# A change to a kernel

A Trainium2 kernel in raw Bass. Each change is traced through the code before it is run; then its result is given, and at the end why.

## The inputs

From the reference program:

~~~python
D_MODEL = 2048
BATCH = 1
SEQ = 256
DEPTH = 2
N_A = (DEPTH + 1) // 2
N_B = DEPTH - N_A
D_RNN = D_MODEL
LRU_BLOCK = 256
N_BLK = D_RNN // LRU_BLOCK
CONV_W = 4
LRU_C = 8.0
N_HEADS = D_MODEL // 128
NOPE_D = 128
ROPE_D = 64
QK_D = NOPE_D + ROPE_D
V_D = 128
Q_LORA = 512
KV_LORA = 512
ROPE_THETA = 10000.0
Q_BLOCK = 128
D_FF = ((8 * D_MODEL // 3 + 255) // 256) * 256
NORM_EPS = 1e-6
kernel_name = "yoco_rglru_mla_hybrid"
_drawn_inputs = setup_inputs
def setup_inputs(seed: int = 0) -> dict:
    key = jax.random.key(seed)
    ks = jax.random.split(key, 32)
    f32 = jnp.float32
    def w(k, shape, fan_in):
        return jax.random.normal(k, shape, f32) * (fan_in ** -0.5)
    def gain(k, shape):
        return 1.0 + 0.02 * jax.random.normal(k, shape, f32)
    def bias(k, shape):
        return 0.02 * jax.random.normal(k, shape, f32)
    x = jax.random.normal(ks[0], (BATCH, SEQ, D_MODEL), f32)
    offset = jax.random.randint(ks[1], (BATCH, 1), 0, 1024, dtype=jnp.int32)
    positions = offset + jnp.arange(SEQ, dtype=jnp.int32)[None, :]
    u = jax.random.uniform(ks[2], (N_A, D_RNN), f32, minval=0.9, maxval=0.999)
    a0 = u ** (1.0 / LRU_C)
    lru_lambda = jnp.log(a0) - jnp.log1p(-a0)
    return {
        "x": x,
        "positions": positions,
        "norm_mix": gain(ks[3], (DEPTH, D_MODEL)),
        "norm_ffn": gain(ks[4], (DEPTH, D_MODEL)),
        "lru_w_in": w(ks[5], (N_A, D_MODEL, 2 * D_RNN), D_MODEL),
        "lru_b_in": bias(ks[6], (N_A, 2 * D_RNN)),
        "lru_conv_w": w(ks[7], (N_A, CONV_W, D_RNN), CONV_W),
        "lru_conv_b": bias(ks[8], (N_A, D_RNN)),
        "lru_w_gate": w(ks[9], (N_A, N_BLK, LRU_BLOCK, 2 * LRU_BLOCK), LRU_BLOCK),
        "lru_b_gate": bias(ks[10], (N_A, N_BLK, 2 * LRU_BLOCK)),
        "lru_lambda": lru_lambda,
        "lru_w_out": w(ks[11], (N_A, D_RNN, D_MODEL), D_RNN),
        "lru_b_out": bias(ks[12], (N_A, D_MODEL)),
        "kv_norm_in": gain(ks[13], (D_MODEL,)),
        "w_dkv": w(ks[14], (D_MODEL, KV_LORA + ROPE_D), D_MODEL),
        "kv_latent_norm": gain(ks[15], (KV_LORA,)),
        "w_ukv": w(ks[16], (KV_LORA, N_HEADS, NOPE_D + V_D), KV_LORA),
        "k_norm": gain(ks[17], (QK_D,)),
        "w_dq": w(ks[18], (N_B, D_MODEL, Q_LORA), D_MODEL),
        "q_latent_norm": gain(ks[19], (N_B, Q_LORA)),
        "w_uq": w(ks[20], (N_B, Q_LORA, N_HEADS, QK_D), Q_LORA),
        "q_norm": gain(ks[21], (N_B, QK_D)),
        "w_o": w(ks[22], (N_B, N_HEADS * V_D, D_MODEL), N_HEADS * V_D),
        "ffn_w_in": w(ks[23], (DEPTH, D_MODEL, 2 * D_FF), D_MODEL),
        "ffn_w_out": w(ks[24], (DEPTH, D_FF, D_MODEL), D_FF),
    }
def setup_inputs(seed=0):
    import zlib
    import numpy as np
    out = dict(_drawn_inputs(seed))
    spreads = {}
    factors = {'norm_mix': 4.633,
     'norm_ffn': 2.833,
     'lru_b_gate': 8.0,
     'kv_norm_in': 8.0,
     'kv_latent_norm': 8.0,
     'k_norm': 8.0,
     'q_latent_norm': 8.0,
     'q_norm': 8.0,
     'lru_b_out': 2.974}
    for name, (base, spread) in spreads.items():
        noise = np.random.default_rng([zlib.crc32(name.encode()), seed]).standard_normal(out[name].shape)
        drawn = base * np.exp(spread * noise) if base else spread * noise
        out[name] = __import__('jax').numpy.asarray(drawn.astype(out[name].dtype))
    for name, factor in factors.items():
        out[name] = (out[name] * factor).astype(out[name].dtype)
    return out
~~~

## The kernel

This version passes the check below. Parts that the changes do not touch are left out, as marked.

~~~python
from contextlib import ExitStack
import numpy as np
import concourse.bass as bass
from concourse import mybir
F32 = mybir.dt.float32
F32R = mybir.dt.float32r
I32 = mybir.dt.int32
ALU = mybir.AluOpType
ACT = mybir.ActivationFunctionType
AX = mybir.AxisListType
P = 128
SEQ = 256
NT = SEQ // P
D = 2048
KT = D // P
FF = 5632
W = 512
KC = 4
FB = FF // W
NB = D // W
HEADS, NOPE, ROPE, QK, VD = 16, 128, 64, 192, 128
PAIRS = HEADS // 2
KV_LORA = Q_LORA = 512
DKV = KV_LORA + ROPE
HALF = DKV // 2
LT = KV_LORA // P
EPS = 1e-6
SCALE = 1.0 / float(np.sqrt(QK))
NEG = -1e30
C_REC = 0
C_GATE = C_REC + 16
C_GEL = C_GATE + 4
C_LOUT = C_GEL + 16
C_UP0 = C_LOUT + 16
C_DOWN0 = C_UP0 + 8 * FB
C_DKV = C_DOWN0 + 4 * FB
C_DQ = C_DKV + 8
C_PAIR = C_DQ + 4
C_WO = C_PAIR + 2 * PAIRS
C_UP1 = C_WO + 16
C_DOWN1 = C_UP1 + 8 * FB
CHUNKS = C_DOWN1 + 4 * FB
DOWN_C = (C_LOUT, C_DOWN0, C_WO, C_DOWN1)
DOWN_G = (4, FB, 4, FB)
DOWN_G0 = (0, 4, 4 + FB, 8 + FB)
HI0 = {"x": 0, "lru": 16, 0: 80, 1: 96, "mix": 112, 2: 128}
LO0 = {"x": 0, 0: 16, 1: 32, "mix": 48, 2: 64}
G_MIX0, G_FFN0, G_KV, G_MIX1, G_FFN1, G_CKV, G_CQ, G_KN, G_QN = 0, 16, 32, 48, 64, 80, 84, 88, 89
ROWS_A = 90
B_IN, CONV_W, CONV_B = 0, 32, 96
ROWS_B = 112
B_GATE, LAM = 0, 32
ROWS_C = 48
def act_slot(g):
    return 4 * g if g < 2 else 8 + 4 * (g % 2)
TWO_PI = (6.28125, float(np.floor((2 * np.pi - 6.28125) * 2 ** 20) / 2 ** 20))
TWO_PI += (float(2 * np.pi - sum(TWO_PI)),)
PI_DOWN = 3.1415925
def build_program(nc, a, out):
    x, positions = a["x"], a["positions"]
    ctx = ExitStack()
    with ctx:
        def sb(name, shape, dt=F32, stack=ctx):
            return stack.enter_context(nc.sbuf_tensor(name, shape, dt))
        def sem(name):
            return ctx.enter_context(nc.semaphore(name))
        h = sb("h", [P, NT, D])
        act_hi = sb("act_hi", [P, KT, SEQ], F32R)
        act_lo = sb("act_lo", [P, KT, SEQ], F32R)
        raw = sb("raw", [P, 4, KC, W])
        w_hi = sb("w_hi", [P, 4, KC, W], F32R)
        w_lo = sb("w_lo", [P, 4, KC, W], F32R)
        gtmp = sb("gtmp", [P, NT, W])
        utmp = sb("utmp", [P, 4, 260])
        ident = sb("ident", [P, P])
        mask = sb("mask", [P, 3 * P])
        cols = sb("cols", [P, 3, P])
        decay = sb("decay", [P, 2, KT])
        stats = sb("stats", [P, 80])
        minus_half = sb("minus_half", [P, 8])
        rope_c = sb("rope_c", [P, 2, NT, ROPE])
        rope_s = sb("rope_s", [P, 2, NT, ROPE])
        with nc.sbuf_tensor("feat", [P, 4 * FB, SEQ], F32) as feat:
            pass
        with ExitStack() as over:
            sb("feat_0_27", [P, 28, SEQ], F32, over)
            rec_split = sb("rec_split", [P, 4, 2, 2, SEQ], F32R, over)
        with ExitStack() as over:
            sb("feat_0_15", [P, 16, SEQ], F32, over)
            v_sb = sb("v_sb", [P, 2, NT, 2, VD], F32, over)
            kn = sb("kn", [P, NT, 2, NOPE], F32, over)
            kr = sb("kr", [P, NT, 2, ROPE], F32, over)
            qn = sb("qn", [P, NT, 2, QK], F32, over)
            qr = sb("qr", [P, NT, 2, ROPE], F32, over)
            rot = sb("rot", [P, NT, 2, ROPE], F32, over)
            kr_all = sb("kr_all", [P, NT, ROPE], F32, over)
            rot_k = sb("rot_k", [P, NT, ROPE], F32, over)
            knT = sb("knT", [P, 2, SEQ], F32, over)
            qnT = sb("qnT", [P, 2, SEQ], F32, over)
            krT = sb("krT", [P, SEQ], F32, over)
            qrT = sb("qrT", [P, 2, SEQ], F32, over)
            pT = sb("pT", [P, 2, 3 * P], F32, over)
        with ExitStack() as over:
            sb("feat_0_19", [P, 20, SEQ], F32, over)
            bout = sb("bout", [P, D], F32, over)
# ... lines 106 to 114 left out
        xn = flat[:, 0:NT * D].rearrange("p (t d) -> p t d", t=NT)
        ckr = flat[:, 0:NT * DKV].rearrange("p (t d) -> p t d", t=NT)
        cq = flat[:, 5 * SEQ:5 * SEQ + NT * Q_LORA].rearrange("p (t d) -> p t d", t=NT)
        gi = gtmp[:, :, :].rearrange("p t w -> p (t w)").rearrange("p (a b) -> p a b", a=4)
        probs = utmp[:, :, :].rearrange("p a b -> p (a b)")[:, 0:2 * 3 * P].rearrange("p (e k) -> p e k", e=2)
        sq = gtmp[:, :, :].rearrange("p t w -> p (t w)")[:, 0:NT * 2 * QK].rearrange("p (t e d) -> p t e d", t=NT, e=2)
        junk = utmp[:, :, :].rearrange("p a b -> p (a b)")[:, 0:2 * W].rearrange("p (t w) -> p t w", t=NT)
        ps = [ctx.enter_context(nc.psum_tensor(f"bank{i}", [P, W], F32)) for i in range(8)]
        SS_X, SS_D, SS_T, RS = 0, 2, 10, 12
        SS_C, RS_C, SS_Q, RS_Q, SS_KR = 20, 22, 24, 26, 28
        SS_K, RS_K, SS_QH, RS_QH = 30, 34, 38, 42
        MX, NMX, PSUMS, RPS = 46, 50, 54, 58
# ... lines 127 to 131 left out
        raw_in = [sem(f"raw_in{s}") for s in range(4)]
        w_hi_done = sem("w_hi_done")
        w_lo_done = sem("w_lo_done")
        chunk_used = sem("chunk_used")
        consts = sem("consts")
        cols_mm = sem("cols_mm")
# ... lines 138 to 218 left out
            yield rows[0:16, 0, :], a["norm_mix"][0].rearrange("(r c) -> r c", c=P)
            yield rows[16:32, 0, :], a["norm_ffn"][0].rearrange("(r c) -> r c", c=P)
            yield rows[32:48, 0, :], a["kv_norm_in"].rearrange("(r c) -> r c", c=P)
            yield rows[48:64, 0, :], a["norm_mix"][1].rearrange("(r c) -> r c", c=P)
            yield rows[64:80, 0, :], a["norm_ffn"][1].rearrange("(r c) -> r c", c=P)
            yield rows[80:84, 0, :], a["kv_latent_norm"].rearrange("(r c) -> r c", c=P)
            yield rows[84:88, 0, :], a["q_latent_norm"][0].rearrange("(r c) -> r c", c=P)
            yield rows[88:89, 0, :], a["k_norm"][0:NOPE].rearrange("(r c) -> r c", c=P)
            yield rows[89:90, 0, :], a["q_norm"][0, 0:NOPE].rearrange("(r c) -> r c", c=P)
            yield rows[0:32, 1, :], a["lru_b_in"][0].rearrange("(r c) -> r c", c=P)
            yield rows[32:96, 1, :], a["lru_conv_w"][0].rearrange("w (r c) -> (w r) c", c=P)
            yield rows[96:112, 1, :], a["lru_conv_b"][0].rearrange("(r c) -> r c", c=P)
            yield rows[0:32, 2, :], a["lru_b_gate"][0].rearrange("n (r c) -> (n r) c", c=P)
            yield rows[32:48, 2, :], a["lru_lambda"][0].rearrange("(r c) -> r c", c=P)
        def rope_loads():
            yield posi[:, :], positions[0].rearrange("(t p) -> p t", p=P)
            yield invf[:, :], a["inv_freq"][0:1, :].broadcast_to([P, 32])
            yield rope_g[:, 0, :], a["k_norm"][NOPE:QK].rearrange("(o d) -> o d", o=1).broadcast_to([P, ROPE])
            yield rope_g[:, 1, :], a["q_norm"][0:1, NOPE:QK].broadcast_to([P, ROPE])
        vec_loads, rope_in_loads = list(vector_loads()), list(rope_loads())
        VEC_ALL, ROPE_ALL = 16 * len(vec_loads), 16 * len(rope_in_loads)
        @block.sync
        def _(sp_):
            for t in range(NT):
                sp_.dma_start(h[:, t, :], x[0, t * P:(t + 1) * P, :]).then_inc(x_in[t], 16)
            def load(m, s, src, dst=None):
                if not (isinstance(m, int) and m == 0):
                    sp_.wait_ge(w_lo_done, 4 * m + s - 3)
                sp_.dma_start(raw[:, s, :, :] if dst is None else dst, src).then_inc(raw_in[s], 16)
            def tile_rows(w, r, c, width=W):
                return w[r:r + KC * P, :].rearrange("(k p) n -> p k n", p=P)[:, :, bass.ds(c, width)]
            w_in = a["lru_w_in"][0]
            for dst, src in vec_loads[:6]:
                sp_.dma_start(dst, src, allow_slow_non_contiguous=True).then_inc(vec_in, 16)
            for s in range(4):
                if s == 1:
                    sp_.wait_ge(vec_in, VEC_ALL)
                load(0, s, tile_rows(w_in, s * KC * P, D))
            with sp_.Fori(1, NB) as j:
                for s in range(4):
                    load(j + C_REC // 4, s, tile_rows(w_in, s * KC * P, j * W + D))
            gate_rows = a["lru_w_gate"][0].rearrange("n d e -> (n d) e")
            for s in range(4):
                load(C_GATE // 4, s, tile_rows(gate_rows, s * KC * P, 0))
            with sp_.Fori(0, NB) as j:
                for s in range(4):
                    load(j + C_GEL // 4, s, tile_rows(w_in, s * KC * P, j * W))
            def down(w, c0, groups):
                by_group = w.rearrange("(g k p) n -> p g k n", k=KC, p=P)
                with sp_.Fori(0, groups) as g:
                    for b in range(NB):
                        src = by_group[:, bass.ds(g, 1), :, b * W:(b + 1) * W]
                        load(g + c0 // 4, b, src.rearrange("p g k n -> p (g k) n"))
            def up(w, c0):
                with sp_.Fori(0, FB) as i:
                    for c in range(8):
                        col = i * W + (c // 4) * FF
                        load(2 * i + (c0 // 4 + c // 4), c % 4, tile_rows(w, (c % 4) * KC * P, col))
            down(a["lru_w_out"][0], C_LOUT, 4)
            up(a["ffn_w_in"][0], C_UP0)
            down(a["ffn_w_out"][0], C_DOWN0, FB)
            for j in range(8):
                src = a["w_dkv"][2 * j * P:(2 * j + 2) * P, :].rearrange("(k p) n -> p k n", p=P)
                dst = raw[:, j % 4, :, :].rearrange("p k n -> p (k n)")[:, 0:2 * DKV]
                load((C_DKV + j) // 4, j % 4, src, dst.rearrange("p (k n) -> p k n", k=2))
            for s in range(4):
                load(C_DQ // 4, s, tile_rows(a["w_dq"][0], s * KC * P, 0))
            w_ukv = a["w_ukv"].rearrange("c h d -> c (h d)")
            w_uq = a["w_uq"][0].rearrange("c h d -> c (h d)")
            with sp_.Fori(0, PAIRS // 2) as i:
                for u in range(2):
                    load(i + C_PAIR // 4, 2 * u, tile_rows(w_ukv, 0, i * (2 * W) + u * W))
                    dst = raw[:, 2 * u + 1, :, :].rearrange("p k n -> p (k n)")[:, 0:KC * 2 * QK]
                    load(i + C_PAIR // 4, 2 * u + 1, tile_rows(w_uq, 0, i * (4 * QK) + u * 2 * QK, 2 * QK),
                         dst.rearrange("p (k n) -> p k n", k=KC))
            down(a["w_o"][0], C_WO, 4)
            up(a["ffn_w_in"][1], C_UP1)
            down(a["ffn_w_out"][1], C_DOWN1, FB)
            out_v = out[0].rearrange("(t p) d -> p t d", p=P)
            for b in range(NB):
                sp_.wait_ge(h_done, 3 * NB + b + 1)
                sp_.dma_start(out_v[:, :, b * W:(b + 1) * W], h[:, :, b * W:(b + 1) * W]).then_inc(stored, 16)
            sp_.wait_ge(stored, 16 * NB)
        def col(row_tile, c):
            return cols[:, row_tile, c:c + 1]
        def stat(c, n=1):
            return stats[:, c:c + n]
        gain = {"x": G_MIX0, 0: G_FFN0, 1: G_KV, "mix": G_MIX1, 2: G_FFN1}
        def hT_psum(b, q):
            return ps[2 * b + q // 2][:, (q % 2) * SEQ:(q % 2 + 1) * SEQ]
        def lru_bank(idx, q):
            return ps[4 * (idx % 2) + q][:, 0:SEQ]
        def latent_psum(i, q):
            return ps[6 - 2 * i + q // 2][:, (q % 2) * SEQ:(q % 2 + 1) * SEQ]
        def kv_psum(t):
            return ps[t][:, :].rearrange("p (e d) -> p e d", e=2)
        def q_psum(t):
            return ps[2 + t][:, 0:2 * QK].rearrange("p (e d) -> p e d", e=2)
        def seen(t):
            return slice(0, P) if t == 0 else slice(P, 3 * P)
        def score_psum(e, t):
            return ps[4 + e][:, seen(t)]
        def prob(e, t):
            return probs[:, e, seen(t)]
        def mask_of(t):
            return mask[:, 0:P] if t == 0 else mask[:, P:3 * P]
        def gate_block_done(eng, n):
            if n % 2:
                eng.wait_ge(chunk_used, C_GATE + n // 2 + 1)
            else:
                eng.wait_ge(gate_half, n // 2 + 1)
        def source_ready(eng, d, g):
            if d == 0:
                eng.wait_ge(y_done, g + 1)
            elif d == 2:
                eng.wait_ge(o_done, 2 * g + 2)
            else:
                f0 = FB * (d // 2)
                eng.wait_ge(gT_act, g + (f0 + 1))
                eng.wait_ge(gT_dve, g + (f0 + 1))
        def chunk_size(n):
            return 2 * DKV if C_DKV <= n < C_DQ else KC * W
        def flat_chunk(buf, s, size):
            return buf[:, s, :, :].rearrange("p k n -> p (k n)")[:, 0:size]
        @block.scalar
        def _(act):
            A = nc.scalar
            def split(m, s):
                if isinstance(m, int) and 4 * m + s >= CHUNKS:
                    return
                size = chunk_size(4 * m + s) if isinstance(m, int) else KC * W
                act.wait_ge(raw_in[s], 16 * m + 16)
                if not (isinstance(m, int) and m == 0):
                    act.wait_ge(chunk_used, 4 * m + s - 3)
                A.activation(flat_chunk(w_hi, s, size), flat_chunk(raw, s, size), ACT.Copy).then_inc(w_hi_done, 1)
            def act_tiles(kind, b):
                if kind != "x":
                    act.wait_ge(hT_mm, kind * NB + b + 1)
                for q in range(4):
                    k = 4 * b + q
                    if kind == "x" and q % 2 == 0:
                        act.wait_ge(xT_mm, k // 2 + 1)
                    A.activation(act_hi[:, k, :], hT_psum(b, q), ACT.Copy,
                                 scale=col(0, gain[kind] + k)).then_inc(act_hi_done, 1)
                    if kind == 1 and q % 2:
                        A.activation(feat[:, k - 1:k + 1, :].rearrange("p a b -> p (a b)"), ps[2 * b + q // 2][:, :],
                                     ACT.Copy).then_inc(hT_copied, 1)
            def squares(d, b):
                act.wait_ge(h_done, d * NB + b + 1)
                if d + b:
                    act.wait_ge(h_sq, d * NB + b)
                for t in range(NT):
                    i = A.activation(junk[:, t, :], h[:, t, b * W:(b + 1) * W], ACT.Square,
                                     accum_out=stat(SS_D + NB * t + b))
                i.then_inc(h_sq, 1)
            def stationary(d, g, slot):
                source_ready(act, d, g)
                if not isinstance(g, int) or g >= 4:
                    act.wait_ge(chunk_used, 4 * g + (DOWN_C[d] - 4))
                elif d == 2:
                    act.wait_ge(chunk_used, DOWN_C[d] - (g == 0))
                else:
                    act.wait_ge(chunk_used, DOWN_C[d] - 3 + g)
                A.activation(act_hi[:, slot:slot + 4, :], feat[:, bass.ds(4 * g, 4), :], ACT.Copy).then_inc(st_hi, 1)
            def gT_out(i, n):
                act.wait_ge(gT_mm, n)
                A.activation(feat[:, bass.ds(4 * i, 2), :], ps[4][:, :].rearrange("p (a b) -> p a b", a=2),
                             ACT.Copy).then_inc(gT_act, 1)
            def down(d):
                def group(g, slot_next, last=False):
                    for b in range(NB):
                        if b == 0 and isinstance(g, int) and g == 0 and d in (1, 3):
                            gT_out(FB - 1, FB * (d // 2) + FB)
                        if b == 0 and not last:
                            stationary(d, g + 1, slot_next)
                        if last and d < 3:
                            squares(d, b)
                            if b >= 1:
                                act_tiles(d, b - 1)
                        split(g + (DOWN_C[d] // 4 + 1), b)
                if DOWN_G[d] > 4:
                    group(0, act_slot(1))
                    group(1, act_slot(2))
                    with act.Fori(0, (DOWN_G[d] - 3) // 2) as i:
                        for u in range(2):
                            group(2 * i + (2 + u), act_slot(3 + u))
                else:
                    for g in range(DOWN_G[d] - 1):
                        group(g, act_slot(g + 1))
                group(DOWN_G[d] - 1, None, last=True)
            def up(f, c0, d):
                def body(i, first):
                    for c in range(8):
# ... lines 412 to 415 left out
                        if c == 3:
                            act.wait_ge(chunk_used, 8 * i + (c0 + 4))
                            if first:
                                act.wait_ge(rstd_done, d + 1)
# ... lines 420 to 422 left out
                            k.then_inc(silu_done, 1)
                        split(2 * i + ((c0 + c + 4) // 4), c % 4)
                        if c == 5 and isinstance(i, int) and i == FB - 1:
                            stationary(d + 1, 0, act_slot(0))
                body(0, True)
# ... lines 428 to 430 left out
            for dst, src in vec_loads[6:]:
                act.dma_start(dst, src, allow_slow_non_contiguous=True).then_inc(vec_in, 16)
            act.wait_ge(x_rstd, 1)
            A.activation(xn[:, 0, :], h[:, 0, :], ACT.Copy, scale=stat(RS)).then_inc(xn_done, 1)
            act.wait_ge(cols_done, 3)
            act_tiles("x", 0)
# ... lines 437 to 443 left out
            def rec_hi_block(n):
                act.wait_ge(conv_done, n // 2 + 1)
                if n == 0:
                    act.wait_ge(rope_done, 1)
                    act.wait_ge(decay_done, 1)
                if n >= 4:
                    gate_block_done(act, n - 4)
                A.activation(rec_split[:, n % 4, 0, :, :], feat[:, 2 * n:2 * n + 2, :], ACT.Copy).then_inc(rec_hi, 1)
            for n in range(C_REC, C_GATE):
                j = n // 4
# ... lines 454 to 461 left out
                if n % 4 == 3:
                    act.wait_ge(chunk_used, n + 1)
                    if j:
                        act.wait_ge(conv_done, j)
# ... lines 466 to 484 left out
            def decay_tiles(k0):
                act.wait_ge(act_hi_done, HI0["lru"] + 16 + 2 * k0 + 8)
                if k0 == 0:
                    act.wait_ge(decay_done, 1)
                    act.wait_ge(chunk_used, C_GEL)
                if k0 >= 8:
                    act.wait_ge(scan_done, k0 - 4)
# ... lines 492 to 501 left out
            def sqrt_batch(bt):
                act.wait_ge(z_done, 2 * (bt + 1))
                s8 = feat[:, 16 + 8 * bt:24 + 8 * bt, :]
                A.activation(s8, s8, ACT.Sqrt).then_inc(sqrt_done, 1)
            for s in range(16):
                n = C_GEL + s
                if s % 4 == 3:
                    j = s // 4
                    act.wait_ge(chunk_used, n + 1)
                    if j:
                        act.wait_ge(y_done, j)
# ... lines 513 to 527 left out
            for j in range(8):
                if j == 0:
                    act_tiles(1, 3)
                    act.wait_ge(hT_copied, 8)
                    act.wait_ge(act_lo_done, LO0[1] + 16)
                act.wait_ge(chunk_used, C_DKV + j + 1)
                for k in (2 * j, 2 * j + 1):
                    A.activation(act_hi[:, k, :], feat[:, k, :], ACT.Copy,
                                 scale=col(0, G_MIX1 + k)).then_inc(act_hi_done, 1)
                if j == 7:
# ... lines 538 to 549 left out
                    i.then_inc(c_sq, 1)
                split((C_DKV + j + 4) // 4, j % 4)
            def latent_hi(i, g0):
                act.wait_ge(cT_mm, i + 1)
                for q in range(LT):
                    A.activation(act_hi[:, 4 * i + q, :], latent_psum(i, q), ACT.Copy,
                                 scale=col(0, g0 + q)).then_inc(c_hi, 1)
            for j in range(4):
                if j == 2:
                    latent_hi(0, G_CKV)
                if j == 3:
                    act.wait_ge(chunk_used, C_DQ + 4)
                    act.wait_ge(c_sq, 1)
                    for t in range(NT):
                        if t:
                            act.wait_ge(cq_done, 1)
                        A.activation(junk[:, t, :], ps[4 + t][:, :], ACT.Square, scale=stat(RS + 4 + t),
                                     accum_out=stat(SS_Q + t)).then_inc(cq_sq, 1)
                split((C_DQ + j + 4) // 4, j)
            def pair(m, u, live=True, mid=True, old=True, first=False, last=False):
                p = 2 * m + u
                def values():
                    act.wait_ge(k_norm, p + 1)
                    for t in range(NT):
                        i = A.activation(v_sb[:, u, t, :, :], kv_psum(t)[:, :, NOPE:NOPE + VD], ACT.Copy)
                    i.then_inc(v_done, 1)
                if old:
                    for e in range(2):
                        act.wait_ge(s_max, 2 * p - 3 + e)
                        for t in range(NT):
                            sl = prob(e, t)
                            i = A.activation(sl, sl, ACT.Exp, bias=stat(NMX + 2 * e + t),
                                             accum_out=stat(PSUMS + 2 * e + t))
                    i.then_inc(s_exp, 1)
                if first:
                    latent_hi(1, G_CQ)
                if live:
                    act.wait_ge(chunk_used, 2 * p + (C_PAIR + 1))
                    if not first:
                        act.wait_ge(q_ss, p)
                    for t in range(NT):
                        i = A.activation(sq[:, t, :, 0:NOPE], kv_psum(t)[:, :, 0:NOPE], ACT.Square)
                    i.then_inc(k_sq, 1)
                if mid:
                    act.wait_ge(t_mm, p)
                    A.activation(knT[:, :, :].rearrange("p e s -> p (e s)"), ps[4][:, :], ACT.Copy, scale=col(0, G_KN))
                    A.activation(qnT[:, :, :].rearrange("p e s -> p (e s)"), ps[5][:, :], ACT.Copy,
                                 scale=col(0, G_QN)).then_inc(t_act, 1)
                if live:
                    split(m + (C_PAIR // 4 + 1), 2 * u)
                if old:
                    act.wait_ge(pt_mm, p - 1)
                    A.activation(pT[:, 0, :], ps[7][:, 0:3 * P], ACT.Copy).then_inc(pt_act, 1)
                if first:
                    values()
                if live:
                    act.wait_ge(chunk_used, 2 * p + (C_PAIR + 2))
                    act.wait_ge(k_ss, p + 1)
                    for t in range(NT):
                        i = A.activation(sq[:, t, :, :], q_psum(t), ACT.Square)
                    i.then_inc(q_sq, 1)
                if old:
                    act.wait_ge(o_mm, p - 1)
                    A.activation(feat[:, bass.ds(2 * p - 4, 2), :], ps[7][:, :].rearrange("p (e s) -> p e s", e=2),
                                 ACT.Copy).then_inc(o_done, 1)
                if live:
                    if not first:
                        values()
                    if last:
                        stationary(2, 0, act_slot(0))
                    split(m + (C_PAIR // 4 + 1), 2 * u + 1)
            pair(0, 0, mid=False, old=False, first=True)
            pair(0, 1, old=False)
            with act.Fori(1, PAIRS // 2 - 1) as m:
                pair(m, 0)
                pair(m, 1)
            pair(PAIRS // 2 - 1, 0)
            pair(PAIRS // 2 - 1, 1, last=True)
            pair(PAIRS // 2, 0, live=False)
            pair(PAIRS // 2, 1, live=False, mid=False)
            down(2)
            up(1, C_UP1, 2)
            down(3)
        @block.vector
        def _(dve):
            V = nc.vector
            def split(m, s):
                if isinstance(m, int) and 4 * m + s >= CHUNKS:
                    return
                size = chunk_size(4 * m + s) if isinstance(m, int) else KC * W
                dve.wait_ge(w_hi_done, 4 * m + s + 1)
                V.tensor_tensor(flat_chunk(w_lo, s, size), flat_chunk(raw, s, size),
                                flat_chunk(w_hi, s, size).bitcast(F32), ALU.subtract).then_inc(w_lo_done, 1)
            def lo_tile(k, src, g):
                return V.scalar_tensor_tensor(out=act_lo[:, k, :], in0=src, scalar=g,
                                              in1=act_hi[:, k, :].bitcast(F32), op0=ALU.mult, op1=ALU.subtract)
            def act_tiles(kind, b):
                for q in range(4):
                    k = 4 * b + q
                    if q % 2 == 0:
                        dve.wait_ge(act_hi_done, HI0[kind] + k + 2)
                        if kind == 1:
                            dve.wait_ge(hT_copied, k // 2 + 1)
                    lo_tile(k, hT_psum(b, q), col(0, gain[kind] + k)).then_inc(act_lo_done, 1)
            def update(d, b):
                dve.wait_ge(chunk_used, DOWN_C[d] + 4 * (DOWN_G[d] - 1) + b + 1)
                if d == 0 and b == 0:
                    dve.wait_ge(bout_added, 1)
                for t in range(NT):
                    hb = h[:, t, b * W:(b + 1) * W]
                    i = V.tensor_tensor(hb, hb, ps[2 * b + t][:, :], ALU.add)
                i.then_inc(h_done, 1)
            def stationary(g, slot, n):
                dve.wait_ge(st_hi, n)
                V.tensor_tensor(act_lo[:, slot:slot + 4, :], feat[:, bass.ds(4 * g, 4), :],
                                act_hi[:, slot:slot + 4, :].bitcast(F32), ALU.subtract).then_inc(st_lo, 1)
            def gT_out(i, n):
                dve.wait_ge(gT_mm, n)
                V.tensor_copy(feat[:, bass.ds(4 * i + 2, 2), :],
                              ps[5][:, :].rearrange("p (a b) -> p a b", a=2)).then_inc(gT_dve, 1)
            def down(d):
                def group(g, slot_next, last=False):
                    for b in range(NB):
                        if b == 0 and isinstance(g, int) and g == 0 and d in (1, 3):
                            gT_out(FB - 1, FB * (d // 2) + FB)
                        if b == 0 and not last:
                            stationary(g + 1, slot_next, g + (DOWN_G0[d] + 2))
                        if last:
                            update(d, b)
                            if d < 3 and b >= 1:
                                act_tiles(d, b - 1)
                        split(g + (DOWN_C[d] // 4 + 1), b)
                if DOWN_G[d] > 4:
                    group(0, act_slot(1))
                    group(1, act_slot(2))
                    with dve.Fori(0, (DOWN_G[d] - 3) // 2) as i:
                        for u in range(2):
                            group(2 * i + (2 + u), act_slot(3 + u))
                else:
                    for g in range(DOWN_G[d] - 1):
                        group(g, act_slot(g + 1))
                group(DOWN_G[d] - 1, None, last=True)
                if d < 3:
                    dve.wait_ge(h_sq, NB * (d + 1))
# ... lines 694 to 697 left out
            def up(f, c0, d):
                def body(i, first):
                    for c in range(8):
# ... lines 701 to 704 left out
                        if c == 7:
                            dve.wait_ge(chunk_used, 8 * i + (c0 + 8))
                            dve.wait_ge(silu_done, i + (FB * f + 1))
                            for t in range(NT):
# ... lines 709 to 720 left out
            def step(ins):
                n_prep[0] += 1
                ins.then_inc(prep, 1)
                dve.wait_ge(prep, n_prep[0])
# ... lines 725 to 728 left out
            def reduce_angle(dst, tmp, shift, quarter):
                r, n = ang[:, dst, :, :], ang[:, tmp, :, :]
                step(V.tensor_scalar(r, ang[:, 0, :, :], float(1 / (2 * np.pi)), shift, ALU.mult, ALU.add))
                step(V.tensor_scalar(n, r, 12582912.0, None, ALU.add))
                step(V.tensor_scalar(n, n, -12582912.0, None, ALU.add))
                step(V.scalar_tensor_tensor(out=r, in0=n, scalar=-TWO_PI[0], in1=ang[:, 0, :, :],
                                            op0=ALU.mult, op1=ALU.add))
                for part in TWO_PI[1:]:
                    step(V.scalar_tensor_tensor(out=r, in0=n, scalar=-part, in1=r, op0=ALU.mult, op1=ALU.add))
                step(V.tensor_scalar(r, r, quarter, PI_DOWN, ALU.add, ALU.min))
                step(V.tensor_scalar(r, r, -PI_DOWN, None, ALU.max))
# ... lines 740 to 752 left out
            def rec_lo_block(n):
                dve.wait_ge(rec_hi, n + 1)
                V.tensor_tensor(rec_split[:, n % 4, 1, :, :], feat[:, 2 * n:2 * n + 2, :],
                                rec_split[:, n % 4, 0, :, :].bitcast(F32), ALU.subtract).then_inc(rec_lo, 1)
# ... lines 757 to 812 left out
            def gain_of_input(hb):
                t4 = feat[:, 16 + 4 * hb:20 + 4 * hb, :]
                dve.wait_ge(tanh_done, 4 * hb + 4)
                V.scalar_tensor_tensor(out=t4, in0=feat[:, 40:44, :], scalar=1.0, in1=t4, op0=ALU.add,
                                       op1=ALU.mult).then_inc(z_step, 1)
                dve.wait_ge(z_step, hb + 1)
                V.tensor_scalar(t4, t4, 1e-34, None, ALU.max).then_inc(z_done, 1)
            def scans(bt):
                dve.wait_ge(sqrt_done, bt + 1)
                dve.wait_ge(ix_done, 4 * (bt + 1))
                s8 = feat[:, 16 + 8 * bt:24 + 8 * bt, :]
                V.tensor_tensor(s8, s8, feat[:, 8 * bt:8 * bt + 8, :], ALU.mult).then_inc(b_done, 1)
                dve.wait_ge(b_done, bt + 1)
                for k in range(8 * bt, 8 * bt + 8):
                    V.tensor_tensor_scan(feat[:, k, :], feat[:, 32 + k % 8, :], feat[:, 16 + k, :], 0.0,
                                         ALU.mult, ALU.add).then_inc(scan_done, 1)
# ... lines 829 to 855 left out
            dve.wait_ge(rope_done, 1)
            kraw = ckr[:, :, KV_LORA:DKV]
            V.tensor_tensor(rot_k[:, :, 0:32], kraw[:, :, 32:64], rope_s[:, 0, :, 0:32], ALU.mult)
            V.tensor_tensor(rot_k[:, :, 32:64], kraw[:, :, 0:32], rope_s[:, 0, :, 32:64], ALU.mult)
# ... lines 860 to 863 left out
            def latent_norm(i, buf, rs):
                dve.wait_ge(c_rstd, i + 1)
                for t in range(NT):
                    k = V.tensor_scalar(buf[:, t, 0:KV_LORA], buf[:, t, 0:KV_LORA], stat(rs + t), None, ALU.mult)
                k.then_inc(c_norm, 1)
            def latent_lo(i, g0):
                for q in range(LT):
                    if q % 2 == 0:
                        dve.wait_ge(c_hi, LT * i + q + 2)
                    lo_tile(4 * i + q, latent_psum(i, q), col(0, g0 + q)).then_inc(c_lo, 1)
            latent_norm(0, ckr, RS_C)
            split((C_DKV + 7 + 4) // 4, 3)
            for j in range(4):
                if j == 2:
                    latent_lo(0, G_CKV)
                if j == 3:
                    dve.wait_ge(chunk_used, C_DQ + 4)
                    for t in (1, 0):
                        if t == 0:
# ... lines 883 to 886 left out
                    latent_norm(1, cq, RS_Q)
                split((C_DQ + j + 4) // 4, j)
            def pair(m, u, live=True, mid=True, old=True, last=False):
                p = 2 * m + u
# ... lines 891 to 900 left out
                                        ALU.mult).then_inc(s_max, 1)
                if old:
                    dve.wait_ge(s_exp, p - 1)
                    V.reciprocal(stat(RPS, 4), stat(PSUMS, 4)).then_inc(s_step, 1)
                    dve.wait_ge(s_step, 3 * p - 3)
                    for e in range(2):
                        for t in range(NT):
                            i = V.tensor_scalar(prob(e, t), prob(e, t), stat(RPS + 2 * e + t), None, ALU.mult)
                    i.then_inc(p_done, 1)
                if mid:
                    dve.wait_ge(t_mm, p)
                    V.tensor_copy(krT[:, :], ps[6][:, 0:SEQ])
                    for e in range(2):
                        rows_e = slice(e * ROPE, (e + 1) * ROPE)
                        i = V.tensor_copy(qrT[rows_e, e, :], ps[6][rows_e, SEQ:2 * SEQ])
                    i.then_inc(t_dve, 1)
                if live and not mid:
                    latent_lo(1, G_CQ)
                if live:
                    dve.wait_ge(k_sq, p + 1)
                    V.tensor_reduce(stat(SS_K, 4), sq[:, :, :, 0:NOPE], AX.X, ALU.add).then_inc(k_ss, 1)
                if old:
                    dve.wait_ge(pt_mm, p - 1)
                    V.tensor_copy(pT[:, 1, :], ps[6][:, 0:3 * P]).then_inc(pt_dve, 1)
                if isinstance(m, int) and p == PAIRS:
                    split(C_WO // 4, 2)
                if mid:
                    split(m + (C_PAIR // 4 + (u + 1) // 2), (2 * u + 3) % 4)
                if live:
                    dve.wait_ge(k_rs, p + 1)
                    for t in range(NT):
                        rs = stat(RS_K + 2 * t, 2)[:, :, None]
                        V.tensor_tensor(kn[:, t, :, :], kv_psum(t)[:, :, 0:NOPE], rs.broadcast_to([P, 2, NOPE]),
                                        ALU.mult)
                        i = V.tensor_tensor(kr[:, t, :, :], kr_all[:, t, None, :].broadcast_to([P, 2, ROPE]),
                                            rs.broadcast_to([P, 2, ROPE]), ALU.mult)
                    i.then_inc(k_norm, 1)
                if live:
                    dve.wait_ge(q_sq, p + 1)
                    V.tensor_reduce(stat(SS_QH, 4), sq[:, :, :, :], AX.X, ALU.add).then_inc(q_ss, 1)
                    if last:
                        stationary(0, act_slot(0), DOWN_G0[2] + 1)
                    else:
                        split(m + (C_PAIR // 4 + 1), 2 * u)
                    dve.wait_ge(q_rs, p + 1)
                    for t in range(NT):
                        rs = stat(RS_QH + 2 * t, 2)[:, :, None]
                        i = V.tensor_tensor(qn[:, t, :, :], q_psum(t), rs.broadcast_to([P, 2, QK]), ALU.mult)
                    i.then_inc(q_step, 1)
                    dve.wait_ge(q_step, 2 * p + 1)
                    for t in range(NT):
                        sn = rope_s[:, 1, t, None, :].broadcast_to([P, 2, ROPE])
                        cs = rope_c[:, 1, t, None, :].broadcast_to([P, 2, ROPE])
                        V.tensor_tensor(rot[:, t, :, 0:32], qn[:, t, :, NOPE + 32:QK], sn[:, :, 0:32], ALU.mult)
                        V.tensor_tensor(rot[:, t, :, 32:64], qn[:, t, :, NOPE:NOPE + 32], sn[:, :, 32:64], ALU.mult)
                        i = V.tensor_tensor(qr[:, t, :, :], qn[:, t, :, NOPE:QK], cs, ALU.mult)
                    i.then_inc(q_step, 1)
                    dve.wait_ge(q_step, 2 * p + 2)
                    V.tensor_tensor(qr[:, :, :, :].rearrange("p t e d -> p (t e d)"),
                                    qr[:, :, :, :].rearrange("p t e d -> p (t e d)"),
                                    rot[:, :, :, :].rearrange("p t e d -> p (t e d)"), ALU.add).then_inc(q_norm, 1)
            pair(0, 0, mid=False, old=False)
            pair(0, 1, old=False)
            with dve.Fori(1, PAIRS // 2 - 1) as m:
                pair(m, 0)
                pair(m, 1)
            pair(PAIRS // 2 - 1, 0)
            pair(PAIRS // 2 - 1, 1, last=True)
            pair(PAIRS // 2, 0, live=False)
            pair(PAIRS // 2, 1, live=False, mid=False)
            down(2)
            up(1, C_UP1, 2)
            down(3)
        @block.gpsimd
        def _(pool):
            G = nc.gpsimd
            n_pool = [0]
            def step(ins):
                n_pool[0] += 1
                ins.then_inc(pool_step, 1)
                pool.wait_ge(pool_step, n_pool[0])
            for dst, src in rope_in_loads:
                pool.dma_start(dst, src, allow_slow_non_contiguous=True).then_inc(rope_in, 16)
            pool.dma_start(bout[:, :], a["lru_b_out"][0:1, :].broadcast_to([P, D])).then_inc(bout_in, 16)
            G.memset(minus_half[:, :], -0.5)
            G.memset(stat(QK_EPS4, 4), QK * EPS)
            G.memset(stat(INV_QK4, 4), 1.0 / QK)
            G.memset(utmp[:, :, 0:3], 0.0)
            G.memset(ident[:, :], 0.0)
# ... lines 990 to 997 left out
            def rstd(ss, rs, n, width, signal):
                step(G.tensor_scalar(stat(rs, n), stat(ss, n), 1.0 / width, EPS, ALU.mult, ALU.add))
                G.tensor_tensor(stat(rs, n), stat(rs, n), minus_half[:, 0:n], ALU.pow).then_inc(signal, 1)
# ... lines 1001 to 1049 left out
        def _(pe):
            T = nc.tensor
            def products(outs, k, t_of, s, kk, c0, width, first, last):
                for t in range(NT):
                    hi, lo = (buf[:, k, t * P:(t + 1) * P] for buf in (act_hi, act_lo))
                    passes = ((hi, w_hi), (hi, w_lo), (lo, w_hi))
                    for n, (x_part, w_part) in enumerate(passes):
                        wp = t_of(w_part, s, kk)[:, c0:c0 + width]
                        i = T.matmul(outs[t], x_part, wp, start=first and n == 0, stop=last and n == 2)
                return i
            def chunk_rows(buf, s, kk):
                return buf[:, s, kk, :]
            def chunk(m, s, outs, k0, first, last, width=W, rows_of=chunk_rows, between=None, at=2):
                pe.wait_ge(w_lo_done, 4 * m + s + 1)
                for kk in range(KC):
                    if kk == at and between:
                        between()
                    i = products(outs, k0 + kk, rows_of, s, kk, 0, width, first and kk == 0, last and kk == KC - 1)
                i.then_inc(chunk_used, 1)
            def transpose_h(d, b):
                pe.wait_ge(h_done, d * NB + b + 1)
                for q in range(4):
                    for t in range(NT):
                        k = 4 * b + q
                        i = T.transpose(hT_psum(b, q)[:, t * P:(t + 1) * P], h[:, t, k * P:(k + 1) * P], ident[:, :])
                i.then_inc(hT_mm, 1)
            def down_block(d, g, slot, b, first=False, last=False, between=None):
                if b == 0:
                    pe.wait_ge(st_lo, g + (DOWN_G0[d] + 1))
# ... lines 1079 to 1102 left out
            def down(d):
                def group(g, slot, first=False, last=False):
                    for b in range(NB):
                        down_block(d, g, slot, b, first, last)
# ... lines 1107 to 1117 left out
            def transpose_g(n):
                pe.wait_ge(g_done, n)
                for q in range(4):
                    for t in range(NT):
                        i = T.transpose(ps[4 + q // 2][:, (q % 2) * SEQ + t * P:(q % 2) * SEQ + (t + 1) * P],
                                        gtmp[:, t, q * P:(q + 1) * P], ident[:, :])
                i.then_inc(gT_mm, 1)
# ... lines 1125 to 1157 left out
            def lru_tiles(idx, s, kks, move, first, last):
                for kk in kks:
                    x_hi, x_lo = move(kk)
                    for q in range(4):
                        wh, wl = (buf[:, s, kk, q * P:(q + 1) * P] for buf in (w_hi, w_lo))
                        for n, (w_part, x_part) in enumerate(((wh, x_hi), (wh, x_lo), (wl, x_hi))):
                            i = T.matmul(lru_bank(idx, q), w_part, x_part, start=first and kk == kks[0] and n == 0,
                                         stop=last and kk == kks[-1] and n == 2)
                return i
            def in_block(idx, m, first):
                for s in range(4):
                    if first:
                        pe.wait_ge(act_lo_done, max(8, 4 * (s + 1)))
                    pe.wait_ge(w_lo_done, 4 * m + s + 1)
                    lru_tiles(idx, s, range(4), lambda kk: (act_hi[:, 4 * s + kk, :], act_lo[:, 4 * s + kk, :]),
                              s == 0, s == 3).then_inc(chunk_used, 1)
            for j in range(NB):
                if j >= 2:
                    pe.wait_ge(act_hi_done, HI0["lru"] + 4 * (j - 1))
                in_block(j, j, j == 0)
            for n in range(8):
                pe.wait_ge(act_hi_done, HI0["lru"] + 4 * (n + 3))
                pe.wait_ge(rec_lo, n + 1)
                pe.wait_ge(w_lo_done, C_GATE + n // 2 + 1)
                kks = (2 * (n % 2), 2 * (n % 2) + 1)
                i = lru_tiles(4 + n, n // 2, kks, lambda kk: (rec_split[:, n % 4, 0, kk % 2, :],
                                                              rec_split[:, n % 4, 1, kk % 2, :]), True, True)
                i.then_inc(chunk_used if n % 2 else gate_half, 1)
            with pe.Fori(0, NB // 2) as j2:
                for u in range(2):
# ... lines 1188 to 1192 left out
            for j in range(8):
                pe.wait_ge(act_lo_done, LO0[1] + max(8, 4 * (j // 2 + 1)))
                pe.wait_ge(w_lo_done, C_DKV + j + 1)
                for kk in range(2):
                    for hf in range(2):
                        def dkv_rows(buf, s, r):
                            return flat_chunk(buf, s, 2 * DKV)[:, r * DKV:(r + 1) * DKV]
                        i = products((ps[2 * hf][:, 0:HALF], ps[2 * hf + 1][:, 0:HALF]), 2 * j + kk, dkv_rows, j % 4,
                                     kk, hf * HALF, HALF, j + kk == 0, j == 7 and kk == 1)
                i.then_inc(chunk_used, 1)
                if j == 0:
                    transpose_h(1, 3)
            def transpose_latent(i, buf):
                pe.wait_ge(c_norm, i + 1)
                for q in range(LT):
                    for t in range(NT):
                        k = T.transpose(latent_psum(i, q)[:, t * P:(t + 1) * P], buf[:, t, q * P:(q + 1) * P],
                                        ident[:, :])
                k.then_inc(cT_mm, 1)
# ... lines 1212 to 1216 left out
            def q_rows(buf, s, kk):
                return flat_chunk(buf, s, KC * 2 * QK)[:, kk * 2 * QK:(kk + 1) * 2 * QK]
            def transpose_heads(p, old):
# ... lines 1220 to 1232 left out
                i.then_inc(t_mm, 1)
            def transpose_probs(p, mid=True):
                pe.wait_ge(p_done, p - 1)
                if mid:
                    pe.wait_ge(t_dve, p)
                for e in range(2):
                    for c in range(3):
                        i = T.transpose(ps[7 - e][:, c * P:(c + 1) * P], probs[:, e, c * P:(c + 1) * P], ident[:, :])
                i.then_inc(pt_mm, 1)
            def attend(p, u):
                pe.wait_ge(pt_act, p - 1)
                pe.wait_ge(pt_dve, p - 1)
                for e in range(2):
                    T.matmul(ps[7][:, e * SEQ:(e + 1) * SEQ], v_sb[:, u, 0, e, :], pT[:, e, 0:SEQ],
                             start=True, stop=False)
                    i = T.matmul(ps[7][:, e * SEQ + P:(e + 1) * SEQ], v_sb[:, u, 1, e, :], pT[:, e, SEQ:3 * P],
                                 start=False, stop=True)
                i.then_inc(o_mm, 1)
            def scores(p):
                pe.wait_ge(t_act, p)
                pe.wait_ge(t_dve, p)
                if isinstance(p, int) and p == 1:
                    pe.wait_ge(qz_done, 1)
                for e in range(2):
                    for t in range(NT):
                        queries, keys = slice(t * P, (t + 1) * P), slice(0, (t + 1) * P)
                        T.matmul(score_psum(e, t), qnT[:, e, queries], knT[:, e, keys], start=True, stop=False)
                        i = T.matmul(score_psum(e, t), qrT[:, e, queries], krT[:, keys], start=False, stop=True)
                i.then_inc(s_mm, 1)
            def pair(m, u, mid=True, old=True):
                p = 2 * m + u
                if mid:
                    pe.wait_ge(v_done, p)
                    pe.wait_ge(k_norm, p)
                else:
                    pe.wait_ge(ckr_done, 4)
                    pe.wait_ge(c_lo, LT)
                chunk(m + C_PAIR // 4, 2 * u, (ps[0][:, :], ps[1][:, :]), 0, True, True,
                      between=None if mid else lambda: transpose_latent(1, cq), at=3)
                if mid:
                    transpose_heads(p, old)
                else:
                    pe.wait_ge(c_lo, 2 * LT)
                chunk(m + C_PAIR // 4, 2 * u + 1, (ps[2][:, 0:2 * QK], ps[3][:, 0:2 * QK]), LT, True, True,
                      2 * QK, q_rows, between=(lambda: transpose_probs(p)) if old else None)
                if old:
                    attend(p, u)
                if mid:
                    scores(p)
# ... lines 1282 to 1298 left out
NAMES = ["x", "positions", "norm_mix", "norm_ffn", "lru_w_in", "lru_b_in", "lru_conv_w", "lru_conv_b", "lru_w_gate",
         "lru_b_gate", "lru_lambda", "lru_w_out", "lru_b_out", "kv_norm_in", "w_dkv", "kv_latent_norm", "w_ukv",
         "k_norm", "w_dq", "q_latent_norm", "w_uq", "q_norm", "w_o", "ffn_w_in", "ffn_w_out"]
def kernel(**inputs):
# ... lines 1303 to 1308 left out
    for name, arr in arrays.items():
        aps[name] = nc.dram_tensor(f"in_{name}", arr.shape, mybir.dt.from_np(arr.dtype), kind="ExternalInput").ap()
        feeds[f"in_{name}"] = arr
    out = nc.dram_tensor("out", (1, SEQ, D), F32, kind="ExternalOutput").ap()
# ... lines 1313 to 1316 left out
~~~

## The check

Each version is built for the chip and then run in the instruction-level simulator with its race detector on. The run must end, and the outputs must be finite and agree with the reference within bounds. A version can fail by a data race, a semaphore race, a deadlock, NaN or inf, wrong values, a read of memory that it has not written, or a refusal by the build. The simulator fills memory that was never written with NaN and refuses most reads of bytes that still belong to an earlier tile.

## Change 1, to the kernel above

~~~diff
--- before.py
+++ after.py
@@ -67,8 +67,9 @@
         h = sb("h", [P, NT, D])
         act_hi = sb("act_hi", [P, KT, SEQ], F32R)
         act_lo = sb("act_lo", [P, KT, SEQ], F32R)
-        raw = sb("raw", [P, 4, KC, W])
         w_hi = sb("w_hi", [P, 4, KC, W], F32R)
+        with nc.sbuf_tensor("raw", [P, 4, KC, W], F32) as raw:
+            pass
         w_lo = sb("w_lo", [P, 4, KC, W], F32R)
         gtmp = sb("gtmp", [P, NT, W])
         utmp = sb("utmp", [P, 4, 260])
@@ -243,7 +244,7 @@
                 sp_.dma_start(h[:, t, :], x[0, t * P:(t + 1) * P, :]).then_inc(x_in[t], 16)
             def load(m, s, src, dst=None):
                 if not (isinstance(m, int) and m == 0):
-                    sp_.wait_ge(w_lo_done, 4 * m + s - 3)
+                    sp_.wait_ge(chunk_used, 4 * m + s - 3)
                 sp_.dma_start(raw[:, s, :, :] if dst is None else dst, src).then_inc(raw_in[s], 16)
             def tile_rows(w, r, c, width=W):
                 return w[r:r + KC * P, :].rearrange("(k p) n -> p k n", p=P)[:, :, bass.ds(c, width)]
@@ -337,16 +338,18 @@
                 eng.wait_ge(gT_act, g + (f0 + 1))
                 eng.wait_ge(gT_dve, g + (f0 + 1))
         def chunk_size(n):
-            return 2 * DKV if C_DKV <= n < C_DQ else KC * W
+            if C_DKV <= n < C_DQ:
+                return 2 * DKV
+            return KC * 2 * QK if C_PAIR <= n < C_WO and n % 2 else KC * W
         def flat_chunk(buf, s, size):
             return buf[:, s, :, :].rearrange("p k n -> p (k n)")[:, 0:size]
         @block.scalar
         def _(act):
             A = nc.scalar
-            def split(m, s):
+            def split(m, s, of_pair=False):
                 if isinstance(m, int) and 4 * m + s >= CHUNKS:
                     return
-                size = chunk_size(4 * m + s) if isinstance(m, int) else KC * W
+                size = chunk_size(4 * m + s if isinstance(m, int) else s + (C_PAIR if of_pair else 0))
                 act.wait_ge(raw_in[s], 16 * m + 16)
                 if not (isinstance(m, int) and m == 0):
                     act.wait_ge(chunk_used, 4 * m + s - 3)
@@ -617,7 +620,7 @@
                         values()
                     if last:
                         stationary(2, 0, act_slot(0))
-                    split(m + (C_PAIR // 4 + 1), 2 * u + 1)
+                    split(m + (C_PAIR // 4 + 1), 2 * u + 1, True)
             pair(0, 0, mid=False, old=False, first=True)
             pair(0, 1, old=False)
             with act.Fori(1, PAIRS // 2 - 1) as m:
@@ -633,10 +636,10 @@
         @block.vector
         def _(dve):
             V = nc.vector
-            def split(m, s):
+            def split(m, s, of_pair=False):
                 if isinstance(m, int) and 4 * m + s >= CHUNKS:
                     return
-                size = chunk_size(4 * m + s) if isinstance(m, int) else KC * W
+                size = chunk_size(4 * m + s if isinstance(m, int) else s + (C_PAIR if of_pair else 0))
                 dve.wait_ge(w_hi_done, 4 * m + s + 1)
                 V.tensor_tensor(flat_chunk(w_lo, s, size), flat_chunk(raw, s, size),
                                 flat_chunk(w_hi, s, size).bitcast(F32), ALU.subtract).then_inc(w_lo_done, 1)
@@ -925,7 +928,7 @@
                 if isinstance(m, int) and p == PAIRS:
                     split(C_WO // 4, 2)
                 if mid:
-                    split(m + (C_PAIR // 4 + (u + 1) // 2), (2 * u + 3) % 4)
+                    split(m + (C_PAIR // 4 + (u + 1) // 2), (2 * u + 3) % 4, True)
                 if live:
                     dve.wait_ge(k_rs, p + 1)
                     for t in range(NT):
~~~

### Trace

1. The diff, hunk by hunk.
 - Allocation: `raw` is opened and closed in a `with ...: pass` after `w_hi`, just before `w_lo = sb("w_lo", ...)`.
 - `load`: the wait moves from `w_lo_done` to `chunk_used`, with the same number `4 * m + s - 3`.
 - `chunk_size`: odd chunks from C_PAIR up to C_WO become `KC * 2 * QK`.
 - ACT `split`: a flag `of_pair` picks the size when `m` is a register.
 - ACT `pair`: the odd split passes True.
 - DVE `split`: the same flag.
 - DVE `pair`: the `mid` split passes True.

2. Where does `raw` lie now? It takes 4·4·512·4 = 32768 bytes per partition and is released at once, as `feat` is before its overlays. `w_lo` is the next allocation, with the same shape and a 4-byte dtype, so it takes the same start. `raw[:, s]` and `w_lo[:, s]` are then the same 8192 bytes for each slot. The total falls by 32 KiB, so space is no issue. Both handles stay named in scope.

3. Is the subtraction legal in place? `V.tensor_tensor(flat_chunk(w_lo, s, size), flat_chunk(raw, s, size), flat_chunk(w_hi, s, size).bitcast(F32), ALU.subtract)` now has out equal to in0, with identical start, step and count. The Trainium skill warns about partly overlapping operands of single-source ops in a 2-port mode, and says that `tensor_tensor` has no such mode. The overlap here is exact and element by element, and fp32 runs at 1x: each element is read before its own result is written. The output is still typed F32R, so the matmul operand is still written by the DVE rounding step. Legal.

4. Does ACT still see the unmodified weights? ACT reads `raw` for chunk n and then does `.then_inc(w_hi_done, 1)`. DVE waits `w_hi_done` at `4 * m + s + 1` = n + 1 before it overwrites the bytes. ACT splits run in chunk order, so that count means chunk n itself has been copied. Closed by the DVE wait.

5. Can a load overwrite low parts that PE still reads? Load n = 4m+s overwrites chunk n−4 and waits `chunk_used >= n - 3`.
 - First trip: n = 4 waits 1, the increment after chunk 0.
 - Middle: n = 200 waits 197, the increment of chunk 196.
 - Gate: chunk 16 is used by blocks 0 and 1. Only the odd block increments `chunk_used`, to 17, which is what load 20 waits for. The even half increments `gate_half`, so it cannot fill the count early.
 - Last: n = CHUNKS − 1 = 347 waits 344.
 The increment sits on the last matmul of the chunk (`i.then_inc(chunk_used, 1)`), and the Trainium skill states that matmuls complete in program order, so the reads of `w_lo` in the passes are over. The old wait on `w_lo_done` would have been too early for this layout; the hunk replaces it.

6. Is the DMA also ordered after the ACT read and the DVE write of chunk n−4? PE waits `w_lo_done` at n−3 before using it (`pe.wait_ge(w_lo_done, 4 * m + s + 1)` in `chunk` and `in_block`). DVE had waited for `w_hi_done`. The chain ACT, DVE, PE, `chunk_used`, DMA covers both. `down_block` and the GEL PE loop are left out in part; their waits on `w_lo_done` are not judged, and the diff leaves them alone.

7. Does DVE's write wait for the new data? ACT waits `raw_in[s]` at `16 * m + 16` before its copy, and DVE follows through `w_hi_done`. With one slot per semaphore, load n cannot be issued before chunk n−4 is consumed, so two loads never share a `raw_in[s]` in flight. No semaphore race.

8. Does the later load make a cycle? ACT's `split` of chunk n waits `raw_in` and then `chunk_used >= n - 3`. The load now needs that same `chunk_used` value first. ACT could never pass this point earlier than that count, so no wait depends on anything new; the load merely loses its head start. The sync queue issues loads in chunk order, and its other waits are `vec_in`, after load 0 has been issued, and `h_done`, after all loads. For n = 4, chunk 0 needs only loads with m = 0, which do not wait. No cycle from the changed wait.

9. Do sizes match the data loaded? C_GATE = 16, C_GEL = 20, C_LOUT = 36, C_UP0 = 52, C_DOWN0 = 140, C_DKV = 184, C_DQ = 192, C_PAIR = 196, C_WO = 212. C_PAIR is a multiple of 4, so odd n means odd slot. Odd pair loads fill `KC * 2 * QK` = 1536 of 2048 elements, and `q_rows` reads at most 1536. The tail of 512 would otherwise be old low parts, subtracted again in place; the new size skips it and nobody reads it. DKV chunks load 1152, split 1152, and `dkv_rows` reads 1152.

10. Do the register calls choose correctly? ACT, m = 1: `split(m + 50, 2u + 1, True)` gives chunks 205 and 207; m = 2 gives 209 and 211. All are odd and below 212, so 1536 is right. DVE, m = 1: `split(m + 49, 3, True)` is 203, then slot 1 of group 51 is 205; m = 2 gives 207 and 209. Right. The even splits lack the flag, so `chunk_size(0)` or `chunk_size(2)` gives 2048, as loaded. `s + C_PAIR` for s = 1, 3 is 197, 199, which gives 1536.

11. The integer edges: ACT and DVE reach 197 and 199 from the DQ loop with exact n, so 1536. DVE `pair(0, 1)` splits 201. DVE `pair(3, 0)` splits 211 with `mid`, `pair(3, 1)` splits 213, and `pair(4, 0)` splits 214 and 215. ACT's `pair(3, 1)` reaches 215. From 212 on the size is 2048, matching the full `w_o` loads. The flag is ignored for an integer m.

12. Could another register split hit a special range? In `down(1)` the loop covers groups 2 to 9 and splits the groups one later, up to chunk group 10 of DOWN0. Group 10 is an integer and splits 184 to 187 at 1152. The visible `up` calls with a register give `chunk_size(c % 4)` = 2048. A suspicion that a DKV chunk is split at full width closes on `group(DOWN_G[d] - 1, None, last=True)`.

13. Could another view lie in the old `raw` or `w_lo` bytes? The definitions of `rows`, `ang` and `rope_g` are left out, so this cannot be settled directly. All four `load(0, s, ...)` calls write `raw` with no wait on any consumer of prepared data, and the ACT wait on `rope_done` before `rec_split` fits the angle data living under `feat`. Nothing printed puts such a view in `w_lo`.

14. Weighing. No fault is met in the printed code. The riskiest new access is the DMA into `raw[:, s]`, which is now PE's low operand; `sp_.wait_ge(chunk_used, 4 * m + s - 3)` closes it. The second, the stale tail in odd pair chunks, is closed by the new `chunk_size`. What remains is the unseen placement of the setup views. The forecast is that the version passes.

Verdict before the run: it passes the check (chance of passing: 90 in 100).

### Result

The version passed the check. It also gave the right result on a Trainium2 chip.

## Why change 1 passed

A near version read memory that it had not written, or went out of bounds:

~~~text
RuntimeError: Attempt to read data for sbuf tensor w_lo (id: 11) accessed memory that's potentially conflicting with
  - raw (line 71, 
~~~

From that version to this one (the hunks that bear on the fault; 2 others are left out):

~~~diff
--- before.py
+++ after.py
@@ -339,5 +339,7 @@
                 eng.wait_ge(gT_dve, g + (f0 + 1))
         def chunk_size(n):
-            return 2 * DKV if C_DKV <= n < C_DQ else KC * W
+            if C_DKV <= n < C_DQ:
+                return 2 * DKV
+            return KC * 2 * QK if C_PAIR <= n < C_WO and n % 2 else KC * W
         def flat_chunk(buf, s, size):
             return buf[:, s, :, :].rearrange("p k n -> p (k n)")[:, 0:size]
@@ -345,12 +347,12 @@
         def _(act):
             A = nc.scalar
-            def split(m, s):
+            def split(m, s, of_pair=False):
                 if isinstance(m, int) and 4 * m + s >= CHUNKS:
                     return
-                size = chunk_size(4 * m + s) if isinstance(m, int) else KC * W
+                size = chunk_size(4 * m + s if isinstance(m, int) else s + (C_PAIR if of_pair else 0))
                 act.wait_ge(raw_in[s], 16 * m + 16)
                 if not (isinstance(m, int) and m == 0):
                     act.wait_ge(chunk_used, 4 * m + s - 3)
-                A.activation(flat_chunk(w_hi, s, size), flat_chunk(w_lo, s, size).bitcast(F32), ACT.Copy).then_inc(w_hi_done, 1)
+                A.activation(flat_chunk(w_hi, s, size), flat_chunk(raw, s, size), ACT.Copy).then_inc(w_hi_done, 1)
             def act_tiles(kind, b):
                 if kind != "x":
@@ -635,10 +637,10 @@
         def _(dve):
             V = nc.vector
-            def split(m, s):
+            def split(m, s, of_pair=False):
                 if isinstance(m, int) and 4 * m + s >= CHUNKS:
                     return
-                size = chunk_size(4 * m + s) if isinstance(m, int) else KC * W
+                size = chunk_size(4 * m + s if isinstance(m, int) else s + (C_PAIR if of_pair else 0))
                 dve.wait_ge(w_hi_done, 4 * m + s + 1)
-                V.tensor_tensor(flat_chunk(w_lo, s, size), flat_chunk(w_lo, s, size).bitcast(F32),
+                V.tensor_tensor(flat_chunk(w_lo, s, size), flat_chunk(raw, s, size),
                                 flat_chunk(w_hi, s, size).bitcast(F32), ALU.subtract).then_inc(w_lo_done, 1)
             def lo_tile(k, src, g):
~~~

The change puts `raw` and `w_lo` on the same bytes, so each read must go through the name that last wrote them, a rule that comes from the message and the stated check. ACT reads `flat_chunk(raw, s, size)` after the DMA wrote `raw`; DVE reads `raw` and writes `w_lo`; PE reads `w_lo`. `sp_.wait_ge(chunk_used, 4 * m + s - 3)` then holds the next load until PE is done.

The near version's ACT copy read `flat_chunk(w_lo, s, size).bitcast(F32)`, bytes that the DMA had written as `raw`. The message names exactly that: a read of `w_lo` conflicting with `raw`. The likely instruction is ACT's first split, since it is the first reader of a loaded chunk; DVE's `in0` had the same form. No wait differs in the printed hunks; the name was wrong.

The weak place left is the tail of odd pair chunks: 1536 elements are loaded, while 2048 would be split. The other 512 hold low parts last written as `w_lo`, so reading them through `raw` would likely be refused too (not run). `return KC * 2 * QK if C_PAIR <= n < C_WO and n % 2 else KC * W` leaves them unread.

The trace in hindsight. The forecast was right. Steps 5 and 6 decided the ordering, steps 9 to 11 the sizes. Step 5 is false in "CHUNKS − 1 = 347 waits 344": C_UP1 is 228, C_DOWN1 316, CHUNKS 360, so the last load is 359 and waits 356; the conclusion stands. Step 8's list of the sync queue's other waits leaves out `sp_.wait_ge(stored, 16 * NB)`, which also comes after all loads, so its conclusion stands too. Step 9 has the 512-element tail right, but gives only that it is "subtracted again in place" and unread; it misses that the read itself would likely be refused. No step tests under which name each reader touches the shared bytes, which is what the near run failed on. Step 13 rested on left-out setup views and step 6 on partly left-out waits of PE; the clean run settles both for the simulator, and the chip gave the right result.

To carry over. When two tensors are laid on the same bytes, list for each read the name it uses and the name that last wrote every byte, the unloaded tail of a short chunk included; then check that the refill waits for the last reader of the second name.
